# A change to a kernel

A Trainium2 kernel in Tile. Each change is traced through the code before it is run; then its result is given, and at the end why.

## The inputs

From the reference program:

~~~python
D_MODEL = 1024
BATCH = 1
SEQ = 512
DEPTH = 2
DA_HEADS = 4
DA_QK_DIM = 64
DA_V_DIM = 2 * DA_QK_DIM
DA_ROT_DIM = DA_QK_DIM // 4
ROPE_THETA = 500000.0
Q_BLOCK = 128
RET_HEADS = 4
RET_QK_DIM = 32
RET_V_DIM = 2 * RET_QK_DIM
RET_THETA = 10000.0
RET_CHUNK = 128
POOL_GROUPS = 4
POOL_DIM = 64
POOL_WINDOWS = (2, 4, 8, 16)
DA_WIDTH = DA_HEADS * DA_V_DIM
RET_WIDTH = RET_HEADS * RET_V_DIM
POOL_WIDTH = POOL_GROUPS * POOL_DIM
MIX_WIDTH = DA_WIDTH + RET_WIDTH + POOL_WIDTH
SPLIT_SIZES = (DA_HEADS * 2 * DA_QK_DIM, DA_HEADS * 2 * DA_QK_DIM, DA_WIDTH,
               RET_HEADS * RET_QK_DIM, RET_HEADS * RET_QK_DIM, RET_WIDTH, RET_WIDTH,
               POOL_WIDTH)
IN_WIDTH = 2560
D_FF = 2816
CONV_WIDTH = 3
EPS = 1e-6
N_META = 16
GRID_W = 64
GLA_HEADS = 4
GLA_DK = 64
GLA_DV = 128
GLA_KEY = GLA_HEADS * GLA_DK
GLA_VAL = GLA_HEADS * GLA_DV
GLA_RANK = 16
GLA_TAU = 16.0
CHUNK = 64
ATT_HEADS = 8
ATT_KV_HEADS = 2
HEAD_DIM = 64
ATT_Q = ATT_HEADS * HEAD_DIM
def setup_inputs(seed=0):
    out = dict(first_inputs(seed))
    for name, value in second_inputs(seed + 1).items():
        if name != "x":
            out[name + "_2"] = value
    return out
def setup_inputs(seed=0):
    import zlib
    import numpy as np
    out = dict(_drawn_inputs(seed))
    spreads = {}
    factors = {'meta_tokens_2': 3.312,
     'norm_gains_2': 4.562,
     'gla_b2_2': 5.688,
     'gla_gn_2': 8.0,
     'q_norm_2': 8.0,
     'k_norm_2': 8.0,
     'b_merge_2': 8.0,
     'final_norm_2': 2.731}
    for name, (base, spread) in spreads.items():
        noise = np.random.default_rng([zlib.crc32(name.encode()), seed]).standard_normal(out[name].shape)
        drawn = base * np.exp(spread * noise) if base else spread * noise
        out[name] = __import__('jax').numpy.asarray(drawn.astype(out[name].dtype))
    for name, factor in factors.items():
        out[name] = (out[name] * factor).astype(out[name].dtype)
    return out
~~~

## The kernel

This version passes the check below. Parts that the changes do not touch are left out, as marked.

~~~python
import math
from contextlib import ExitStack
import numpy as np
import concourse.bacc as bacc
import concourse.bass as bass
import concourse.tile as tile
from concourse import mybir
from concourse._compat import with_exitstack
from concourse.bass_utils import run_bass_kernel_spmd
F32 = mybir.dt.float32
F32R = mybir.dt.float32r
BF16 = mybir.dt.bfloat16
I32 = mybir.dt.int32
AF = mybir.ActivationFunctionType
ALU = mybir.AluOpType
AX = mybir.AxisListType
PSUM = bass.MemoryType.PSUM
D = 1024
NX = 512
NMETA = 16
T2 = NX + NMETA
NK = 8
DFF = 2816
NF = DFF // 128
L = 2
EPS = 1e-6
LAM_INIT = [0.8 - 0.6 * math.exp(-0.3 * l) for l in range(L)]
# ... lines 28 to 30 left out
SW16 = [(i + 16) % 32 for i in range(32)]
NSLOT = 63
FA = (1.5, 0.8), (1.5, 0.8)
FQ = 4.0, 4.0
LAG = 2
PO = ()
PR = 0
NO = 2
NR = 5
FRL = 1.5
FRN = 2.0
VG = 3
RG = 9
FG = (2.5, 1.0)
FR = 0.0
WB = {1024: {"raw": 3, "whi": 5, "wlo": 5}, 512: {"raw": 6, "sum": 4, "whi": 8, "wlo": 8}}
LEAD = 6
USES = {"p1": ("a",), "p2": ("b",), "p6": ("s2",), "p5": ("s1",), "p7": ("s3",), "p4": ("d",), "p3": ("s4",), "g": "ab", "u": "cd"}
ROUNDS = (8, 16, NF)
DIRECT = (0, 1), (3,)
ORD = "f A0 B0 C1 D1 f E2 F2 G3"
VQ = 1
UO = ((0, 1, 2, 3),) * 3 + ((3, 2, 1, 0),)
FD = (1.3, 1.3, 1.3, 1.3, 1.3, 1.3)
MID = 4
class Net:
    def __init__(self, ctx, tc, d):
        nc = self.nc = tc.nc
        self.tc = tc
        self.d = d
        self.n = 0
        self.xp = ctx.enter_context(tc.tile_pool(name="xp", bufs=1))
        self.cp = ctx.enter_context(tc.tile_pool(name="cp", bufs=1))
        self.sp = ctx.enter_context(tc.tile_pool(name="sp", bufs=NSLOT))
        self.mp = ctx.enter_context(tc.tile_pool(name="mp", bufs=24))
        self.qp = ctx.enter_context(tc.tile_pool(name="qp", bufs=8))
# ... lines 67 to 72 left out
        self.got = {}
        self.forms = None
        self.early = 3
        self.pinned = False
        self.last = {}
        self.cst = self.cp.tile([128, 144], F32, name="cst")
        self.v2 = self.cp.tile([128, 2 * V2 + 8], F32, name="v2")
        self.v1 = self.slot("v1")
        self.xt = [self.xp.tile([128, T2], F32, name=f"xt{k}") for k in range(NK)]
        nc.scalar.dma_start(self.v1[:, : 2 * V1], d["vec1"])
        nc.gpsimd.dma_start(self.cst, d["cst"])
        nc.scalar.dma_start(self.v2, d["vec2"])
        self.pre = []
# ... lines 86 to 89 left out
    def begin(self, srcs, T, g):
# ... lines 91 to 94 left out
        for k in range(0, NK, 2):
            for i, ((raw, _, _), s) in enumerate(zip(ws, srcs)):
                o = 128 * k % self.wu
                nc.sync.dma_start(raw[128 * k // self.wu][:, o : o + 256], s[:, 128 * k : 128 * k + 256])
                if i == 0:
                    nc.sync.dma_start(self.xt[k][:, :NX], self.d["x"][k])
            nc.sync.dma_start(self.xt[k + 1][:, :NX], self.d["x"][k + 1])
        for k in range(NK):
            nc.gpsimd.dma_start(self.xt[k][:, NX:T2], self.d["meta"][k])
# ... lines 104 to 116 left out
    def nm(self, s):
        self.n += 1
        return f"{s}_{self.n}"
    def slot(self, name, dt=F32):
        return self.sp.tile([128, T2], dt, tag="s", name=self.nm(name))
    def small(self, name, dt=F32):
        return self.mp.tile([128, 32], dt, tag="m", name=self.nm(name))
    def sq128(self, name):
        return self.qp.tile([128, 128], F32, tag="q", name=self.nm(name))
    def units(self, n):
        if n != self.wu:
            self.wstack.close()
            self.wu = n
            self.wp = self.wstack.enter_context(self.tc.tile_pool(name=f"wp{self.nm('u')}", bufs=1))
    def psum(self, block):
        if block == self.block:
            return
        self.pstack.close()
        self.block = block
        mk = lambda n, b: self.pstack.enter_context(self.tc.tile_pool(name=n, bufs=b, space=PSUM))
        if block == 1:
            self.psF, self.psA = mk("psF", 2), mk("psA", 4)
        else:
            self.psP = mk("psP", 3)
        self.psS = mk(f"psS{block}", 2)
    def P(self, name):
        return self.psP.tile([128, 2, 512], F32, tag="P", name=self.nm(name))
    def S(self, name):
        return self.psS.tile([128, 512], F32, tag="S", name=self.nm(name))
    def F(self, name):
        return self.psF.tile([128, 512], F32, tag="F", name=self.nm(name))
    def A(self, name):
        return self.psA.tile([128, 512], F32, tag="A", name=self.nm(name))
    @staticmethod
    def flat(p):
        return p.rearrange("p a b -> p (a b)")[:, 256 : 256 + T2]
    def fill(self, us):
        while us > 0:
            c = next(self.filler, None)
            if c is None:
                return
            us -= c
    def need(self, *keys):
        for k in keys:
            while k not in self.got:
                if next(self.filler, None) is None and k not in self.got:
                    raise KeyError(k)
        r = [self.got.pop(k) for k in keys]
        return r if len(r) > 1 else r[0]
    def drain(self):
        for _ in self.filler:
            pass
    def table(self, f, r):
        self.nc.scalar.activation(self.small("tab")[:1, :1], r[:1, :1], f, scale=0.0)
    def wload(self, src):
        if self.pre:
            return self.pre.pop(0)
        w = []
        for c in range(0, src.shape[-1], self.wu):
            n = min(self.wu, src.shape[-1] - c)
            raw, hi, lo = (self.wtile(t) for t in ("raw", "whi", "wlo"))
            self.nc.sync.dma_start(raw[:, :n], src[:, c : c + n])
            self.wsplit(raw, hi, lo, slice(0, n))
            w.append((hi, lo))
        return tuple(zip(*w))
    def wtiles(self):
        return tuple([self.wtile(t) for _ in range(1024 // self.wu)] for t in ("raw", "whi", "wlo"))
    def wtile(self, n):
        dt = F32 if n in ("raw", "sum") else F32R
        return self.wp.tile([128, self.wu], dt, tag=n, name=self.nm(n), bufs=WB[self.wu][n])
    def wcol(self, w, c, n):
        u, o = c // self.wu, c % self.wu
        return w[u][:, o : o + n]
    def wsplit(self, raw, hi, lo, c):
        h = self.nc.scalar.activation(hi[:, c], raw[:, c], AF.Copy)
        l = self.nc.vector.tensor_tensor(out=lo[:, c], in0=raw[:, c], in1=hi[:, c], op=ALU.subtract)
        return h, l
    def split(self, a, name):
        nc = self.nc
        T = a.shape[-1]
        h = self.slot(name + "h", F32R)
        l = self.slot(name + "l", F32R)
        nc.scalar.activation(h[:, :T], a, AF.Copy)
        nc.vector.tensor_tensor(out=l[:, :T], in0=a, in1=h[:, :T], op=ALU.subtract)
        return h, l
    def mm(self, *a, **k):
        i = self.nc.tensor.matmul(*a, **k)
        if self.pinned:
            self.tc.keep_in_program_order(i)
    def queue(self, key, i):
        if key in self.last:
            self.tc.add_manual_dep(
                i.ins, self.last[key], mybir.DependencyInfo(mybir.DependencyClass.NoSync, mybir.DependencyReason.DATA),
                reason="queue",
            )
        self.last[key] = i.ins.name
    def mm3(self, ps, w, wc, xs, T, first, last, M=128, halves=(0, 1)):
        wh, wl = w
        xh, xl = xs
        whole = T == NX and len(halves) == 2
        for i, (a, b) in enumerate(((wh, xh), (wh, xl), (wl, xh))):
            st, sp = first and i == 0, last and i == 2
# ... lines 219 to 229 left out
    def outs(self, n, T, name="g", tag=None):
        if self.block == 1:
            ps = [(tag or self.A)(name) for _ in range(n)]
            return [(p, p) for p in ps]
        ps = [self.P(name) for _ in range(n)]
        return [(p[:, 0, :], p[:, 0, :]) if T == NX else (p, self.flat(p)) for p in ps]
    def group(self, srcs, xs, T, ps, halves=((0, 1),), r=None):
        ws = [self.wload(c) for c in srcs]
        rb = None
        for hv in halves:
            for k in range(NK):
                for w, o in zip(ws, ps):
                    self.mm3(o[0], w, k * 128, xs[k], T, k == 0, k == NK - 1, halves=hv)
                if r is not None and hv is halves[-1] and k == MID:
                    rb = self.stats2(r, T)
        return rb
    def job(self, key, srcs, xs, T, evac, M=128):
        us = (6 * 0.113 if T == T2 else 3 * 0.216)
        res = []
        for i, src in enumerate(srcs):
            w = self.wload(src)
            p = self.outs(1, T, tag=self.block == 1 and self.F)[0]
            for k in range(NK):
                self.mm3(p[0], w, k * M, xs[k], T, k == 0, k == NK - 1, M)
                yield us
            res.append(evac(i, p[1]))
        self.got[key] = res[0] if len(res) == 1 else res
    def xsplit(self, k, g, c=slice(0, NX), dst=None):
        if g is None:
            return None
        nc = self.nc
        x = self.xt[k][:, c]
        h, l = dst or (self.slot("xh", F32R), self.slot("xl", F32R))
        nc.scalar.activation(h[:, c], x, AF.Copy, scale=g)
        nc.vector.scalar_tensor_tensor(out=l[:, c], in0=x, scalar=g, in1=h[:, c], op0=ALU.mult, op1=ALU.subtract)
        return h, l
    def sumsq(self, k, src, c):
        nc = self.nc
        if k == 0:
            if c.start == 0:
                self.acc = self.slot("acc")
            nc.scalar.activation(self.acc[:, c], src, AF.Square)
        else:
            sq = self.slot("sq")
            nc.scalar.activation(sq[:, c], src, AF.Square)
            nc.vector.tensor_tensor(out=self.acc[:, c], in0=self.acc[:, c], in1=sq[:, c], op=ALU.add)
    def finish(self, k, T, g):
        c = slice(0, T)
        r = self.xsplit(k, g(k), c)
        self.sumsq(k, self.xt[k][:, c], c)
        if self.forms is not None and NK // 2 <= k < NK // 2 + self.early:
            self.form(k - NK // 2, T, g)
        return r
    def form(self, k, T, g):
        nc = self.nc
        a, b = slice(0, T // 2), slice(T // 2, T)
        x1, x2 = self.xt[k], self.xt[k + NK // 2]
        g1, g2 = g(k), g(k + NK // 2)
        t, u, v = self.slot("tt"), self.slot("tu"), self.slot("tv")
        stt = lambda o, i, s, j: nc.vector.scalar_tensor_tensor(
            out=o, in0=i, scalar=s, in1=j, op0=ALU.mult, op1=ALU.subtract
        )
        nc.scalar.activation(t[:, a], x1[:, a], AF.Copy, scale=g1)
        stt(u[:, a], x1[:, b], g1, t[:, a])
        stt(v[:, a], x2[:, b], g2, u[:, a])
        nc.vector.tensor_tensor(out=u[:, b], in0=v[:, a], in1=t[:, a], op=ALU.subtract)
        stt(v[:, b], x2[:, a], g2, v[:, a])
        self.forms.append((self.split(u[:, :T], "fu"), self.split(v[:, :T], "fv")))
    def compact(self, sq, blocks, col, ps, off=0, stride=1):
        nc = self.nc
        w = col.shape[-1]
        for b in blocks:
            n = 128 if b < 4 else NMETA
            c = off + b * stride
            nc.tensor.matmul(ps[:n, c : c + w], lhsT=sq[:, b * 128 : b * 128 + n], rhs=col, start=True, stop=True)
    def rsqrt(self, ps, blocks, w, f=None, scale=None):
        nc = self.nc
        meta = 4 in blocks
        a0, n = w * blocks[0], w * (blocks[-1] + 1)
        m0 = 4 * w
        t = self.small("rs_t")
        if meta:
            nc.gpsimd.memset(t[:, m0:n], 1.0)
        parts = [(128, blocks[0], min(blocks[-1] + 1, 4))] + ([(NMETA, 4, 5)] if meta else [])
        for p, b0, b1 in parts:
            o, i = t[:p, w * b0 : w * b1], ps[:p, w * b0 : w * b1]
            if f is not None:
                ft = f[:p, b0:b1].unsqueeze(2).to_broadcast([p, b1 - b0, w])
                o3, i3 = (v.rearrange("p (b w) -> p b w", w=w) for v in (o, i))
                nc.vector.tensor_tensor(out=o3, in0=i3, in1=ft, op=ALU.mult)
                i = o
            if scale is None:
                nc.vector.tensor_scalar(out=o, in0=i, scalar1=EPS, scalar2=None, op0=ALU.add)
            else:
                nc.vector.tensor_scalar(out=o, in0=i, scalar1=scale, scalar2=EPS, op0=ALU.mult, op1=ALU.add)
        ty = self.small("rs_y")
        t, y, a, b = t[:, a0:n], ty[:, a0:n], self.small("rs_a")[:, a0:n], self.small("rs_b")[:, a0:n]
# ... lines 327 to 329 left out
        nc.vector.tensor_scalar(
            out=y.bitcast(I32), in0=a.bitcast(I32), scalar1=-1, scalar2=0x5F3759DF, op0=ALU.mult, op1=ALU.add
        )
        nc.vector.tensor_tensor(out=a, in0=y, in1=y, op=ALU.mult)
        nc.vector.tensor_tensor(out=a, in0=a, in1=t, op=ALU.mult)
        nc.vector.scalar_tensor_tensor(out=b, in0=a, scalar=-10.0 / 3, in1=a, op0=ALU.add, op1=ALU.mult)
        nc.vector.scalar_tensor_tensor(out=y, in0=b, scalar=5.0, in1=y, op0=ALU.add, op1=ALU.mult)
        nc.vector.scalar_tensor_tensor(out=a, in0=y, scalar=-0.5 * 0.375**3, in1=y, op0=ALU.mult, op1=ALU.mult)
        nc.vector.tensor_tensor(out=a, in0=a, in1=t, op=ALU.mult)
        i = nc.vector.scalar_tensor_tensor(out=y, in0=a, scalar=1.5 * 0.375, in1=y, op0=ALU.add, op1=ALU.mult)
        self.chain = i.ins.name
        return ty
# ... lines 342 to 354 left out
    def bc_ps(self, T):
        return self.S("bc") if T == NX else self.flat(self.P("bc"))
    def stats(self, T):
        ps = self.S("ssq")
        bl = range(4 if T == NX else 5)
        self.compact(self.acc, bl, self.c1024, ps)
        return self.rsqrt(ps, bl, 1)
    def stats2(self, r, T):
        rb = self.slot("rbc")
        for bl in (range(4),) if T == NX else (range(4), (4,)):
            bc = self.S("bc")
            t0 = 128 * bl[0]
            n = min(T - t0, NX)
            self.bcast(r, bl, bc, base=t0)
            self.nc.scalar.copy(rb[:, t0 : t0 + n], bc[:, :n])
        return rb
    def mul_r(self, ps, rb, name):
        T = ps.shape[-1]
        t = self.slot(name)
        self.nc.vector.tensor_tensor(out=t[:, :T], in0=ps, in1=rb[:, :T], op=ALU.mult)
        return t
    def rope(self, t, C, Sn, mask, T, name, pool=None):
        nc = self.nc
        s = self.slot(name + "s")
        nc.vector.stream_shuffle(out=s[:, :T], in_=t[:, :T], mask=mask)
        o = self.slot(name)
        (pool or nc.vector).tensor_tensor(out=o[:, :T], in0=t[:, :T], in1=C[:, :T], op=ALU.mult)
        nc.vector.tensor_tensor(out=s[:, :T], in0=s[:, :T], in1=Sn[:, :T], op=ALU.mult)
        nc.vector.tensor_tensor(out=o[:, :T], in0=o[:, :T], in1=s[:, :T], op=ALU.add)
        return o
    def load(self, name, src, n):
        t = self.slot(name)
        self.nc.gpsimd.dma_start(t[: src.shape[0], :n], src)
        return t
    def c1(self, l, off):
        return lambda k: self.v1[:, l * V1 + off + k : l * V1 + off + k + 1]
    def evac_y(self, m, ps, c, gcol, y=None):
        nc = self.nc
        y = y or self.slot("y")
        self.sumsq(m, ps, c)
        nc.scalar.activation(y[:, c], ps, AF.Copy, scale=gcol(m))
        return y
    def out1(self, srcs, ks, ins, ys, gcol, next_g, tn):
# ... lines 398 to 401 left out
        H = (slice(0, 256), slice(256, NX))
# ... lines 403 to 434 left out
    def mixer1(self, l, xs):
        nc, d = self.nc, self.d
        wi = d["w_in"]
        T = NX
        B4 = range(4)
        V = slice(0, NX)
# ... lines 441 to 482 left out
        def job_u1():
            w = self.wload(wi[l, 5])
            p = self.A("u1")
            for k in range(NK):
                self.mm3(p, w, k * 128, xs[k], T, k == 0, k == NK - 1)
                yield 0.65
            self.got["u1"] = p
        def evac_g(i, p):
            g = self.mul_r(p, rb, "gr")
            nc.scalar.activation(g[:, V], g[:, V], AF.Silu)
            return g
# ... lines 494 to 511 left out
        PE_ = lambda m: nc.gpsimd if m in PO else nc.vector
# ... lines 513 to 533 left out
        def jobs():
            yield from job_u1()
            yield from job_vr()
            for h in range(5):
                if h == VG:
                    yield from self.job("g", [wi[l, 2], wi[l, 3]], xs, T, evac_g)
                if h == VQ:
                    yield from job_vda()
                if h == 4:
                    break
                yield from self.job(("qk", h), [wi[l, 6 + 2 * h], wi[l, 7 + 2 * h]], xs, T, evac_qk)
# ... lines 545 to 572 left out
        def pool_out(i, pl):
            py = self.S("py")
            nc.tensor.matmul(py, lhsT=pw[:, 128 * i : 128 * i + 128], rhs=pl[:, V], start=True, stop=True)
            yp = self.slot("yp")
            nc.scalar.activation(yp[:, V], py, AF.Copy, scale=self.c1(l, 35)(i))
            return self.split(yp[:, V], "op")
# ... lines 579 to 644 left out
        def ret_gate():
            gs = self.need("g")
            for i, os in enumerate(o_ret):
                nc.vector.tensor_tensor(out=os[:, V], in0=os[:, V], in1=gs[i][:, V], op=ALU.mult)
                o_ret[i] = mixl[4 + i] = self.split(os[:, V], "ore")
        mbf = self.cp.tile([128, 128], BF16, name=self.nm("mbf"), tag="mbf")
        ibf = self.cp.tile([128, 128], BF16, name=self.nm("ibf"), tag="ibf")
# ... lines 652 to 674 left out
        worder = [6, 7, 4, 5, 0, 1, 2, 3]
        def s1(h, i):
            if i == UO[h][0]:
                qk[h] = self.need(("qk", h))
# ... lines 679 to 693 left out
        def sB(h, i, st, scs):
# ... lines 695 to 712 left out
            return p[0]
        def s2(h, i, p):
            n = 128 * (i + 1)
            tr = self.S("dtr")
            for j in range(i + 1):
                nc.tensor.transpose(tr[:, 128 * j : 128 * j + 128], p[:, 128 * j : 128 * j + 128], self.ident)
            return tr
        def sD(h, i, tr):
            n = 128 * (i + 1)
            at = self.slot("dat")
            nc.scalar.copy(at[:, :n], tr[:, :n])
            return at
        od = {}
        def s3(h, i, at):
            if i == UO[h][0]:
                od[h] = self.S("od"), self.small("dss")
            o, ss = od[h]
            c = slice(128 * i, 128 * i + 128)
            for j in range(i + 1):
                nc.tensor.matmul(
                    o[:, c], lhsT=at[:, 128 * j : 128 * j + 128], rhs=vda[j][:, 128 * h : 128 * h + 128],
                    start=j == 0, stop=j == i,
                )
        def s4(h, i):
            o, ss = od[h]
            sq = self.sq128("dsq")
# ... lines 739 to 752 left out
        def fin2(os):
            tr = self.S("dto")
            for b in B4:
                c = slice(128 * b, 128 * b + 128)
                nc.tensor.transpose(tr[:, c], os[:, c], self.ident)
            h, l = self.slot("odh", F32R), self.slot("odl", F32R)
            g = nlam[:, 1:2]
            nc.scalar.activation(h[:, V], tr, AF.Copy, scale=g)
            nc.vector.scalar_tensor_tensor(
                out=l[:, V], in0=tr, scalar=g, in1=h[:, V], op0=ALU.mult, op1=ALU.subtract
            )
            o_da.append((h, l))
        mixl = {6: o_pool[0], 7: o_pool[1]}
        wouts = {}
        def wo_group(ms, tag):
            p = self.outs(len(ms), T, "wo", tag)
            w = [self.wload(d["w_out"][l, m]) for m in ms]
            wouts[ms] = (p, w)
            for n, k in enumerate(worder[:7]):
                while len(o_da) <= k if k < 4 else k not in mixl:
                    yield 1e9
                src = o_da[k] if k < 4 else mixl[k]
                for j in range(len(ms)):
                    self.mm3(p[j][0], w[j], 128 * k, src, T, n == 0, False)
                    yield 0.65
        def tail_jobs(t):
            yield from t
            yield from wo_group((0, 1), self.F)
        self.filler = tail_jobs(self.filler)
        q4 = []
        N = 16
# ... lines 784 to 816 left out
        for _ in wo_group((2, 3), self.A):
# ... lines 818 to 835 left out
    def mlp1(self, l, xs, next_g, tn):
        nc, d = self.nc, self.d
        V = slice(0, NX)
# ... lines 839 to 842 left out
        def conv(m):
            cs = []
            for c, u in zip((m, m + NF), pend[m]):
                o = self.slot("cc")
                nc.scalar.activation(o[:, V], u[:, 16:T2], AF.Identity, scale=w2(c), bias=cb(c))
                for s, w in ((15, w1), (14, w0)):
                    nc.vector.scalar_tensor_tensor(
                        out=o[:, V], in0=u[:, s : s + NX], scalar=w(c), in1=o[:, V], op0=ALU.mult, op1=ALU.add
                    )
                cs.append(o)
            nc.scalar.activation(cs[0][:, V], cs[0][:, V], AF.Gelu_apprx_tanh)
            nc.vector.tensor_tensor(out=cs[1][:, V], in0=cs[0][:, V], in1=cs[1][:, V], op=ALU.mult)
            acts.append(self.split(cs[1][:, V], "ca"))
        self.psum(1)
        for m in range(NF):
            if m == 0:
                p4 = self.outs(4, NX, "up")
                p2 = self.outs(2, NX, "up", self.F)
                r = self.stats(NX)
                src = [up[l, i // 2 + NF * (i % 2)] for i in range(6)]
                self.group(src[:4], xs, NX, p4, halves=((0,), (1,)))
                self.group(src[4:5], xs, NX, p2[:1])
                rb = self.group(src[5:], xs, NX, p2[1:], r=r)
            if m < 3:
                ps = (p4 + p2)[2 * m : 2 * m + 2]
            else:
                ps = self.outs(2, NX, "up")
# ... lines 870 to 872 left out
            for p in ps:
                u = self.slot("cu")
                nc.gpsimd.memset(u[:, 14:16], 0.0)
                nc.vector.tensor_tensor(out=u[:, 16:T2], in0=p[1], in1=rb[:, V], op=ALU.mult)
                us.append(u)
# ... lines 878 to 883 left out
        gcol = self.c1(l, 24)
        srcs = lambda m: d["w_down"][l, m]
        for m in range(NK - 1):
            p = self.outs(1, NX, "dn")[0]
            self.down(srcs(m), acts, NX, p)
            ys.append(self.evac_y(m, p[1], V, gcol))
        return self.out1(
            [[srcs(NK - 1)]], [(0, 128 * k, k) for k in range(NF)], acts, ys, gcol, next_g, tn
        )
    def down(self, src, acts, T, p):
        n = len(acts)
        for k in range(n):
            if 128 * k % self.wu == 0:
                w = self.wload(src[:, 128 * k : min(128 * k + self.wu, 128 * n)])
            self.mm3(p[0], w, 128 * k % self.wu, acts[k], T, k == 0, k == n - 1)
    def c2(self, l, off):
        return lambda k: self.v2[:, l * V2 + off + k : l * V2 + off + k + 1]
    def parts_of(self, gsrc, usrc):
        nc = self.nc
        t = {}
        def get(n):
            if n in t:
                return t[n]
            if n in "abcd":
                h = slice(512 * (n in "bd"), 512 * (n in "bd") + 512)
                t[n] = self.wtile("raw")
                self.queue("raw", nc.sync.dma_start(t[n], (gsrc if n in "ab" else usrc)[:, h]))
            else:
                i, j = {"s1": "cd", "s2": ("s1", "a"), "s3": "ac", "s4": ("b", "s2")}[n]
                i, j = get(i), get(j)
                t[n] = self.wtile("sum")
                op = ALU.add if n == "s1" else ALU.subtract
                self.queue("sum", nc.vector.tensor_tensor(out=t[n], in0=i, in1=j, op=op))
            return t[n]
        def parts(n):
            h, l = self.wtile("whi"), self.wtile("wlo")
            ih, il = self.wsplit(get(n), h, l, slice(0, 512))
            self.queue("whi", ih)
            self.queue("wlo", il)
            return h, l
        return parts
    def prod(self, o, w, xs, c, first):
        for k in range(NK // 2):
            l = slice(128 * k, 128 * k + 128)
            for i, (a, b) in enumerate(((0, 0), (0, 1), (1, 0))):
                self.mm(
                    o, lhsT=w[a][:, l], rhs=xs[k][b][:, c], start=first and k == 0 and i == 0,
                    stop=k == NK // 2 - 1 and i == 2, skip_group_check=not first,
                )
    def whole(self, i, xs, T, rb, act):
        ps = {}
        def one(o):
            def go(w, kd):
                p = self.outs(1, T, "gu")[0]
                w = tuple(zip(*w))
                for k in range(NK):
                    self.mm3(p[0], w, k * 128, xs[k], T, k == 0, k == NK - 1)
                ps[o] = self.mul_r(p[1], rb, "fg") if o == "g" else p[1]
                if o == "u":
                    act(i, ps["g"], ps["u"], False)
            return go
        return {"g": one("g"), "u": one("u")}
    def strassen(self, i, xs, T, rb, act):
        nc = self.nc
        h = T // 2
        a, b = slice(0, h), slice(h, T)
        x1, x2 = xs[: NK // 2], xs[NK // 2 :]
        f1, f2 = zip(*self.forms)
        s, u = self.slot("fg"), self.slot("fu")
        tt = lambda o, i, j, op: nc.vector.tensor_tensor(out=o, in0=i, in1=j, op=op)
        bank = lambda kd, n: self.P(n)[:, 0, :h] if kd == "P" else self.S(n)[:, :h]
        ps = {}
        def p1(w, kd):
            Y = ps["Y"] = bank(kd, "y")
            self.prod(Y, w[0], x1, a, True)
            nc.scalar.copy(s[:, a], Y)
        def p2(w, kd):
            X = bank(kd, "x")
            self.prod(X, w[0], x2, a, True)
            tt(s[:, a], X, s[:, a], ALU.add)
        def p6(w, kd):
            self.prod(ps["Y"], w[0], f2, a, False)
            nc.scalar.copy(s[:, b], ps["Y"])
        def p5(w, kd):
            Z = ps["Z"] = bank(kd, "z")
            self.prod(Z, w[0], f1, a, True)
        def p7(w, kd):
            self.prod(ps["Y"], w[0], f1, b, False)
            nc.scalar.copy(u[:, b], ps["Y"])
            tt(u[:, b], ps["Z"], u[:, b], ALU.add)
        def p4(w, kd):
            self.prod(ps["Y"], w[0], f2, b, False)
            nc.scalar.copy(u[:, a], ps["Y"])
        def p3(w, kd):
            self.prod(ps["Z"], w[0], x2, b, False)
            tt(s[:, b], ps["Z"], s[:, b], ALU.add)
            act(i, s, u[:, :T], True)
        return {"p1": p1, "p2": p2, "p6": p6, "p5": p5, "p7": p7, "p4": p4, "p3": p3}
    @staticmethod
    def product_order(kinds):
        LAT = 24
        need = {"p6": ("p1",), "p5": ("p1",), "p7": ("p6", "p5"), "p4": ("p7",), "p3": ("p7",), "p2": ("p1",)}
        takes = {"p1": "PS", "p5": "SP", "p2": "SP", "g": "P", "u": "P"}
        frees = {"p4": "p1", "p3": "p5", "p2": "p2", "g": "g", "u": "u"}
        left = [(m, o) for m, kd in enumerate(kinds) for o in (("p1", "p2", "p6", "p5", "p7", "p4", "p3") if kd == "7" else ("g", "u"))]
        end, out, t = {}, [], 0
        pool, has = {"P": [0] * 3, "S": [0] * 2}, {}
        inf = 10**9
        while left:
            first = left[0][0]
            best = None
            for m, o in left:
                if m > first + 1:
                    break
                if any((m, d) not in end for d in need.get(o, ())):
                    continue
                at = max([t] + [end[m, d] + (0 if (d, o) in (("p1", "p2"), ("p1", "p5"), ("p5", "p7")) else LAT) for d in need.get(o, ())])
                kd = None
                if o in takes:
                    at, _, kd = min((max(at, min(pool[q])), j, q) for j, q in enumerate(takes[o]))
                    if at >= inf:
                        continue
                if best is None or at < best[0]:
                    best = (at, m, o, kd)
            at, m, o, kd = best
            t = at + (48 if o in ("g", "u") else 12)
            end[m, o] = t
            left.remove((m, o))
            if kd:
                j = pool[kd].index(min(pool[kd]))
                pool[kd][j] = inf
                has[m, o] = kd, j
            if o in frees:
                q, j = has[m, frees[o]]
                pool[q][j] = t + LAT
            out.append((m, o, kd))
        return out
    def ffn2(self, l, f, xs, g, next_g, out=None):
        nc, d = self.nc, self.d
        T = NX if (l, f) == (L - 1, 1) else T2
# ... lines 1024 to 1030 left out
        if (l, f) == (0, 0):
            r = self.stats(T)
            for n in (3,) + (1,) * (NR - 3):
                ps = self.outs(n, T, "gu")
                o = len(done)
                last = o + n == NR
                hv = ((0,), (1,)) if n > 1 else ((0, 1),)
                rb = self.group(srcs[o : o + n], xs, T, ps, halves=hv, r=r if last else None)
                for p in ps:
                    if last:
                        done.append(self.mul_r(p[1], rb, "fg")[:, :T])
                        continue
                    t = self.slot("gur")
                    nc.scalar.copy(t[:, :T], p[1])
                    done.append(t[:, :T])
                for _ in range(2 * (n > 1) + (n == 1 and not last)):
                    self.form(len(self.forms), T, g)
        def act(i, s, u, scale):
            if scale:
                nc.vector.tensor_tensor(out=s[:, :T], in0=s[:, :T], in1=rb[:, :T], op=ALU.mult)
            nc.scalar.activation(s[:, :T], s[:, :T], AF.Silu)
            nc.vector.tensor_tensor(out=s[:, :T], in0=s[:, :T], in1=u, op=ALU.mult)
            acts[i] = self.split(s[:, :T], "fa")
        new = []
        seven = lambda m: not (m in DIRECT[bool(done)] or done[2 * m : 2 * m + 2])
        def forms(n=NK // 2):
            for _ in range(min(n, NK // 2 - len(self.forms))):
                self.form(len(self.forms), T, g)
        ahead = [2 * m for m in range(2)] if not done else [4, 0, 2]
        m0 = 0
        for m1 in ROUNDS:
            ms = list(range(m0, m1))
            if ahead and not done:
                po = self.outs(3, T, "gu")
                r = self.stats(T)
                rb = self.group(srcs[:3], xs, T, po, r=r)
                done_ = [p[1] for p in po]
            for o in ahead:
                ps = (done or done_)[o : o + 2]
                if len(ps) == 1:
                    p = self.outs(1, T, "gu")
                    self.group([srcs[o + 1]], xs, T, p)
                    ps = ps + [p[0][1]]
                gt = ps[0] if o == 4 else self.mul_r(ps[0], rb, "fg")
                if not done:
                    act(o // 2, gt, ps[1], False)
                forms(1 + (o == 0) - (o == 4))
                if done:
                    act(o // 2, gt, ps[1], False)
                ms = ms[1:]
            if ahead:
                self.last["wlo"] = self.last["sum"] = self.chain
            ahead = ()
            forms()
            self.pinned = True
            get, w, do = {}, {}, {}
            order = self.product_order(["7" if seven(m) else "2" for m in ms])
            for n in range(len(order) + LEAD):
                if n < len(order):
                    i, o, _ = order[n]
                    if i not in get:
                        get[i] = self.parts_of(srcs[2 * ms[i]], srcs[2 * ms[i] + 1])
                    w[i, o] = [get[i](p) for p in USES[o]]
                if n >= LEAD:
                    i, o, kd = order[n - LEAD]
                    m = ms[i]
                    if i not in do:
                        f = self.strassen if seven(m) else self.whole
                        do[i] = f(m - m0, xs, T, rb, act)
                    do[i][o](w.pop((i, o)), kd)
            self.pinned = False
            fin = m1 == NF
            if fin:
                self.forms, self.early = self.next_forms, 2
            dsrc = lambda i: dw[i][:, 128 * m0 : 128 * m1]
            for i in range(NK - 2 if fin and out is not None else NK):
                p = self.outs(1, T, "dn")[0]
                self.down(dsrc(i), acts, T, p)
# ... lines 1109 to 1112 left out
                )
                nc.vector.tensor_tensor(out=xv, in0=t[:, :T], in1=xv, op=ALU.add)
                if fin:
                    new.append(self.finish(i, T, next_g))
            if fin and out is not None:
                self.ending(out, [self.wload(dsrc(i)) for i in (NK - 2, NK - 1)], acts, rb)
            acts.clear()
            m0 = m1
        return new
    def ending(self, out, ws, acts, rf):
        nc = self.nc
        ps = [[self.outs(1, NX, "dn")[0][0] for _ in ws], [self.outs(1, NX, "dn")[0][0], self.S("dl")]]
        n = len(acts)
        bcs = []
        for hf in range(2):
            c = slice(256 * hf, 256 * hf + 256)
            bl = (2 * hf, 2 * hf + 1)
            for m, p, w in zip((NK - 2, NK - 1), ps[hf], ws):
# ... lines 1131 to 1136 left out
                )
                nc.vector.tensor_tensor(out=xv, in0=t[:, c], in1=xv, op=ALU.add)
                self.sumsq(m, xv, c)
            pss = self.S("ssq")
            self.compact(self.acc, bl, self.c1024, pss)
            bc = self.S("bc")
            self.bcast(self.rsqrt(pss, bl, 1), bl, bc)
# ... lines 1144 to 1148 left out
    def finals(self, out, rb, c):
        nc = self.nc
        for k in range(NK):
            y = self.slot("fy")
            nc.vector.scalar_tensor_tensor(
                out=y[:, c], in0=self.xt[k][:, c], scalar=self.v2[:, 2 * V2 + k : 2 * V2 + k + 1],
                in1=rb[:, c], op0=ALU.mult, op1=ALU.mult,
            )
            (nc.sync if k % 2 else nc.scalar).dma_start(out[k][:, c], y[:, c])
    def mixer2(self, l, xs, next_g):
        nc, d = self.nc, self.d
        last = l == L - 1
        T = T2
        TO = NX if last else T2
        B5 = range(5)
        BO = range(4 if last else 5)
        self.psum(2)
        w2 = d["w_in2"]
        PERM = lambda b: (128, b * 128) if b < 4 else (NMETA, NX)
# ... lines 1168 to 1182 left out
        def to_tok(t, blocks):
            p = self.P("tt")
            for b in blocks:
                n, t0 = PERM(b)
                o = p[:, 0, t0 : t0 + 128] if b < 4 else p[:n, 1, :128]
                nc.tensor.transpose(o, t[:, t0 : t0 + n], self.ident)
            return p
        va = [self.slot("va") for _ in range(4)]
        vam = self.slot("vam")
        def evac_t(name):
            return lambda i, p: self.mul_r(p, rb, name)
        def evac_raw(i, p):
            t = self.slot("qx")
            nc.scalar.copy(t, p)
            return t
        def evac_lr(i, p):
            lr = self.slot("lr")
            nc.vector.tensor_tensor(out=lr[:32], in0=p[:32], in1=rb[:32], op=ALU.mult)
            nc.gpsimd.memset(lr[32:33, :], 1.0)
            return lr
        def put_v(h, t):
            p = to_tok(t, B5)
            for b in range(4):
                nc.scalar.copy(va[b][:, 128 * h : 128 * h + 128], p[:, 0, 128 * b : 128 * b + 128])
            nc.scalar.copy(vam[:NMETA, 128 * h : 128 * h + 128], p[:NMETA, 1, :128])
        def gate(i, m):
            g = self.need(("g", i, m))
            nc.scalar.activation(g[:, :TO], g[:, :TO], AF.Sigmoid, bias=self.c2(l, 32 + 8 * i)(m))
            return g
# ... lines 1212 to 1243 left out
        def qk_norm(t, name):
            sq = self.slot("qsq")
            nc.scalar.activation(sq, t, AF.Square)
            vs = self.S("qva")
            self.compact(sq, B5, self.hm64, vs, 0, 2)
            rv = self.rsqrt(vs, B5, 2, r2)
            for p, b0, b1 in ((128, 0, 4), (NMETA, 4, 5)):
                o = rv[:p, 2 * b0 : 2 * b1].rearrange("p (b w) -> p b w", w=2)
                nc.vector.tensor_tensor(
                    out=o, in0=o, in1=r[:p, b0:b1].unsqueeze(2).to_broadcast([p, b1 - b0, 2]), op=ALU.mult
                )
            return rv
        def q_ready(j, t):
            rv = qk_norm(t, "q")
            sc = self.small("qsc")
            nc.vector.tensor_scalar(out=sc[:, 0:8], in0=rv[:, 0:8], scalar1=0.125, scalar2=None, op0=ALU.mult)
            nc.vector.tensor_scalar(out=sc[:, 8:16], in0=rv[:, 0:8], scalar1=-0.125, scalar2=None, op0=ALU.mult)
            q = self.rope(t, qc, qs, SW16, T, "qxr")
            if not last:
                bc = self.S("bcm")
                self.bcast(rv, (4,), bc, heads=2, base=NX)
                nc.vector.tensor_tensor(out=mq32[:, 16 * j : 16 * j + 16], in0=q[:, NX:T2], in1=bc[:, :NMETA], op=ALU.mult)
            return q, sc
# ... lines 1267 to 1298 left out
        def q_stack(q):
            res = []
            for hf in range(2):
                a, o = slice(64 * hf, 64 * hf + 64), slice(64 - 64 * hf, 128 - 64 * hf)
                s = self.slot("qst", F32R)
                nc.scalar.activation(s[a], q[a], AF.Copy)
                nc.vector.tensor_tensor(out=s[o], in0=q[a], in1=s[a], op=ALU.subtract)
                res.append(s)
            return res
        def s1(sc, terms):
            for jj, kc in ((0, slice(0, 256)), (1, slice(256, T2))):
                o = sc[:, 0, 256:512] if jj == 0 else sc[:, 1, 0 : T2 - 256]
                ops = [(q, kk) for q, hf in terms for kk in kst[hf]]
                for i, (q, kk) in enumerate(ops):
                    nc.tensor.matmul(o, lhsT=q, rhs=kk[:, kc], start=i == 0, stop=i == len(ops) - 1)
        def softmax(sc, scale, nscale):
            st = self.small("st")
            f = self.flat(sc)
            nc.vector.reduce_max(out=st[:, 0:1], in_=f, axis=AX.X)
            nc.vector.tensor_scalar(out=st[:, 1:2], in0=st[:, 0:1], scalar1=nscale, scalar2=None, op0=ALU.mult)
            p = self.slot("pp")
            nc.scalar.activation(p, f, AF.Exp, scale=scale, bias=st[:, 1:2], accum_out=st[:, 2:3])
            nc.vector.reciprocal(out=st[:, 3:4], in_=st[:, 2:3])
            nc.vector.tensor_scalar_mul(p, p, st[:, 3:4])
            return sc, p
        def s2(sc, p):
            tr = self.S("ptr")
            for b in range(4):
                nc.tensor.transpose(tr[:, 128 * b : 128 * b + 128], p[:, 128 * b : 128 * b + 128], self.ident)
            trm = sc[:NMETA, 1, 384:512]
            nc.tensor.transpose(trm, p[:, NX:T2], self.ident)
            pt, ptm = self.slot("pt"), self.sq128("ptm")
            nc.scalar.copy(pt[:, :NX], tr)
            nc.scalar.copy(ptm[:NMETA, :], trm)
            return pt, ptm
        def s3(o, ptp, n=128):
            for b in range(5):
                for hf in range(2):
                    a = slice(64 * hf, 64 * hf + 64)
                    pt, ptm = ptp[hf]
                    c = slice(0, 128) if n == 128 else a
                    lh = vb[:, 128 * b + 64 * hf : 128 * b + 64 * hf + 64] if b < 4 else vbm[:NMETA, a]
                    rh = pt[:, 128 * b + c.start : 128 * b + c.stop] if b < 4 else ptm[:NMETA, c]
                    nc.tensor.matmul(o[a], lhsT=lh, rhs=rh, start=b == 0, stop=b == 4)
        o_b = []
        def evac_o(j, o):
            h, lo = self.slot("obh", F32R), self.slot("obl", F32R)
            nc.scalar.activation(h[:, :NX], o, AF.Copy)
            nc.vector.tensor_tensor(out=lo[:, :NX], in0=o, in1=h[:, :NX], op=ALU.subtract)
            o_b.append((h, lo))
# ... lines 1349 to 1351 left out
        N = len(units)
# ... lines 1353 to 1408 left out
        gt, ab = [], []
# ... lines 1410 to 1432 left out
        def v_of(b, h):
            return va[b][:, 128 * h : 128 * h + 128] if b < 4 else vam[:NMETA, 128 * h : 128 * h + 128]
        qd, kd, sm = {}, {}, {}
        seqs = [[4, 0, 1, 2, 3], [3, 2, 1, 0] if last else [3, 2, 1, 0, 4]]
        def g1(f, dr):
            ap = self.P("ga")
            af = ap.rearrange("p a b -> p (a b)")
# ... lines 1440 to 1461 left out
            return f, dr, em
        def g2(f, dr, em):
            bl = sorted(seqs[dr][:-1])
            tk, tkm = self.slot("kt"), None
# ... lines 1466 to 1515 left out
        for b in BO:
# ... lines 1517 to 1528 left out
            for dr in range(2):
                A = self.slot("A")
# ... lines 1531 to 1619 left out
    def final(self, out):
        self.finals(out, self.stats2(self.stats(NX), NX), slice(0, NX))
ALL = ("m1", 0), ("f1", 0), ("m1", 1), ("f1", 1), ("f2", 0, 0), ("m2", 0), ("f2", 0, 1), ("f2", 1, 0), ("m2", 1), ("f2", 1, 1), ("end",)
# ... lines 1623 to 1666 left out
def fcol(v):
    return np.ascontiguousarray(np.asarray(v).reshape(-1, 128).T)
def chunks(w):
    *b, K, M = w.shape
    nb = len(b)
    w = w.reshape(*b, K // 128, 128, M // 128, 128)
    w = w.transpose(*range(nb), nb + 2, nb + 1, nb, nb + 3)
    return np.ascontiguousarray(w.reshape(*b, M // 128, 128, K))
def constants():
# ... lines 1676 to 1688 left out
    def table(rot, width, theta, reps):
        inv = f(theta) ** (-np.arange(0, rot, 2, dtype=f) / f(rot))
        ang = (pos[:, None] * inv[None, :].astype(f)).astype(f)
        cs, sn = np.cos(ang).astype(f).T, np.sin(ang).astype(f).T
        h = rot // 2
        C = np.ones((width, NX), f)
        S = np.zeros((width, NX), f)
        C[:h], C[h:rot] = cs, cs
        S[:h], S[h:rot] = -sn, sn
        return np.stack([np.tile(C, (reps, 1)), np.tile(S, (reps, 1))])
# ... lines 1699 to 1716 left out
    colp = np.tile(np.arange(64), NX // 64).astype(f)
    C = np.ones((64, T2), f)
    S = np.zeros((64, T2), f)
# ... lines 1720 to 1724 left out
    c["rope_ax"] = np.stack([np.tile(C, (2, 1)), np.tile(S, (2, 1))])
# ... lines 1726 to 1810 left out
def kernel(**inputs):
    arrays = layout(inputs)
    nc = bacc.Bacc("TRN2", target_bir_lowering=False, num_devices=1)
    d = {
        n: nc.dram_tensor(n, v.shape, mybir.dt.from_np(v.dtype), kind="ExternalInput").ap()
        for n, v in arrays.items()
    }
    out = nc.dram_tensor("out", (NK, 128, NX), F32, kind="ExternalOutput").ap()
# ... lines 1819 to 1825 left out
~~~

## The check

Each version is built for the chip and then run in the instruction-level simulator with its race detector on. The run must end, and the outputs must be finite and agree with the reference within bounds. A version can fail by a data race, a semaphore race, a deadlock, NaN or inf, wrong values, a read of memory that it has not written, or a refusal by the build. The simulator fills memory that was never written with NaN and refuses most reads of bytes that still belong to an earlier tile. Tile gives a tile its slot at its first write; tiles of one tag take their slots in the order in which the code first writes them, while other ready work may be reordered; a deadlock over slots is found when the kernel is built. The race detector takes semaphore waits and drains, with what follows from them, as order. Queue order serves between TensorE's matmuls and transposes, except in the row-tile case below; on another engine it does not order a compute instruction's write after an earlier compute instruction's read, whatever the distance. It also counts as data races, when nothing orders them, two engines on one PSUM bank and 32-partition quadrant, reads included; two matmuls from different row tiles of one tiling mode into one bank and quadrant; and two Pool instructions in which different Q7 cores both read or both write the same 16 partitions, the cores being counted from each operand's start partition. A wait on an engine's compute instruction covers its earlier compute instructions. Most reads of SBUF or PSUM bytes last written under another tensor's name are refused, padding included.

## Change 1, to the kernel above

~~~diff
--- before.py
+++ after.py
@@ -43,9 +43,10 @@
 RG = 9
 FG = (2.5, 1.0)
 FR = 0.0
-WB = {1024: {"raw": 3, "whi": 5, "wlo": 5}, 512: {"raw": 6, "sum": 4, "whi": 8, "wlo": 8}}
+WB = {1024: {"raw": 3, "whi": 5, "wlo": 5}, 512: {"raw": 6, "sum": 4, "acc": 2, "whi": 7, "wlo": 7}}
 LEAD = 6
-USES = {"p1": ("a",), "p2": ("b",), "p6": ("s2",), "p5": ("s1",), "p7": ("s3",), "p4": ("d",), "p3": ("s4",), "g": "ab", "u": "cd"}
+AHEAD = 5
+USES = {"p1": ("a",), "p2": ("b",), "p6": ("t2",), "p5": ("t1",), "p7": ("t4",), "p4": ("d",), "p3": ("t3",), "g": "ab", "u": "cd"}
 ROUNDS = (8, 16, NF)
 DIRECT = (0, 1), (3,)
 ORD = "f A0 B0 C1 D1 f E2 F2 G3"
@@ -182,7 +183,7 @@
     def wtiles(self):
         return tuple([self.wtile(t) for _ in range(1024 // self.wu)] for t in ("raw", "whi", "wlo"))
     def wtile(self, n):
-        dt = F32 if n in ("raw", "sum") else F32R
+        dt = F32 if n in ("raw", "sum", "acc") else F32R
         return self.wp.tile([128, self.wu], dt, tag=n, name=self.nm(n), bufs=WB[self.wu][n])
     def wcol(self, w, c, n):
         u, o = c // self.wu, c % self.wu
@@ -286,15 +287,18 @@
         x1, x2 = self.xt[k], self.xt[k + NK // 2]
         g1, g2 = g(k), g(k + NK // 2)
         t, u, v = self.slot("tt"), self.slot("tu"), self.slot("tv")
-        stt = lambda o, i, s, j: nc.vector.scalar_tensor_tensor(
-            out=o, in0=i, scalar=s, in1=j, op0=ALU.mult, op1=ALU.subtract
+        stt = lambda o, i, s, j, op=ALU.subtract: nc.vector.scalar_tensor_tensor(
+            out=o, in0=i, scalar=s, in1=j, op0=ALU.mult, op1=op
         )
-        nc.scalar.activation(t[:, a], x1[:, a], AF.Copy, scale=g1)
-        stt(u[:, a], x1[:, b], g1, t[:, a])
-        stt(v[:, a], x2[:, b], g2, u[:, a])
-        nc.vector.tensor_tensor(out=u[:, b], in0=v[:, a], in1=t[:, a], op=ALU.subtract)
+        nc.scalar.activation(t[:, a], x1[:, b], AF.Copy, scale=g1)
+        stt(u[:, a], x1[:, a], g1, t[:, a])
+        stt(u[:, b], x2[:, b], g2, t[:, a])
+        stt(v[:, a], x1[:, a], g1, u[:, b], ALU.add)
         stt(v[:, b], x2[:, a], g2, v[:, a])
-        self.forms.append((self.split(u[:, :T], "fu"), self.split(v[:, :T], "fv")))
+        h, l = self.slot("fvh", F32R), self.slot("fvl", F32R)
+        nc.scalar.activation(h[:, :T], v[:, :T], AF.Copy, scale=-1.0)
+        stt(l[:, :T], v[:, :T], -1.0, h[:, :T])
+        self.forms.append((self.split(u[:, :T], "fu"), (h, l)))
     def compact(self, sq, blocks, col, ps, off=0, stride=1):
         nc = self.nc
         w = col.shape[-1]
@@ -901,19 +905,23 @@
     def parts_of(self, gsrc, usrc):
         nc = self.nc
         t = {}
+        src = {n: (gsrc if n in "ab" else usrc)[:, 512 * (n in "bd") : 512 * (n in "bd") + 512] for n in "abcd"}
+        of = {"t1": "cd", "t2": ("t1", "a"), "t3": ("t2", "b")}
+        def ahead(n):
+            if n in of:
+                for x in of[n]:
+                    ahead(x)
+            elif n not in t:
+                t[n] = self.wtile("acc" if n == "t4" else "raw")
+                self.queue("raw", nc.sync.dma_start(t[n], src["a" if n == "t4" else n]))
+                if n == "t4":
+                    nc.gpsimd.dma_start(t[n], src["c"], accum_op=ALU.add)
         def get(n):
-            if n in t:
-                return t[n]
-            if n in "abcd":
-                h = slice(512 * (n in "bd"), 512 * (n in "bd") + 512)
-                t[n] = self.wtile("raw")
-                self.queue("raw", nc.sync.dma_start(t[n], (gsrc if n in "ab" else usrc)[:, h]))
-            else:
-                i, j = {"s1": "cd", "s2": ("s1", "a"), "s3": "ac", "s4": ("b", "s2")}[n]
-                i, j = get(i), get(j)
+            ahead(n)
+            if n not in t:
+                i, j = (get(x) for x in of[n])
                 t[n] = self.wtile("sum")
-                op = ALU.add if n == "s1" else ALU.subtract
-                self.queue("sum", nc.vector.tensor_tensor(out=t[n], in0=i, in1=j, op=op))
+                self.queue("sum", nc.vector.tensor_tensor(out=t[n], in0=i, in1=j, op=ALU.add))
             return t[n]
         def parts(n):
             h, l = self.wtile("whi"), self.wtile("wlo")
@@ -921,7 +929,7 @@
             self.queue("whi", ih)
             self.queue("wlo", il)
             return h, l
-        return parts
+        return parts, ahead
     def prod(self, o, w, xs, c, first):
         for k in range(NK // 2):
             l = slice(128 * k, 128 * k + 128)
@@ -1049,7 +1057,10 @@
             if scale:
                 nc.vector.tensor_tensor(out=s[:, :T], in0=s[:, :T], in1=rb[:, :T], op=ALU.mult)
             nc.scalar.activation(s[:, :T], s[:, :T], AF.Silu)
-            nc.vector.tensor_tensor(out=s[:, :T], in0=s[:, :T], in1=u, op=ALU.mult)
+            if scale:
+                nc.vector.scalar_tensor_tensor(out=s[:, :T], in0=u, scalar=-1.0, in1=s[:, :T], op0=ALU.mult, op1=ALU.mult)
+            else:
+                nc.vector.tensor_tensor(out=s[:, :T], in0=s[:, :T], in1=u, op=ALU.mult)
             acts[i] = self.split(s[:, :T], "fa")
         new = []
         seven = lambda m: not (m in DIRECT[bool(done)] or done[2 * m : 2 * m + 2])
@@ -1085,12 +1096,16 @@
             self.pinned = True
             get, w, do = {}, {}, {}
             order = self.product_order(["7" if seven(m) else "2" for m in ms])
-            for n in range(len(order) + LEAD):
-                if n < len(order):
-                    i, o, _ = order[n]
+            for n in range(-AHEAD, len(order) + LEAD):
+                if n + AHEAD < len(order):
+                    i, o, _ = order[n + AHEAD]
                     if i not in get:
                         get[i] = self.parts_of(srcs[2 * ms[i]], srcs[2 * ms[i] + 1])
-                    w[i, o] = [get[i](p) for p in USES[o]]
+                    if o == "p7":
+                        get[i][1]("t4")
+                if 0 <= n < len(order):
+                    i, o, _ = order[n]
+                    w[i, o] = [get[i][0](p) for p in USES[o]]
                 if n >= LEAD:
                     i, o, kd = order[n - LEAD]
                     m = ms[i]
~~~

### Trace

1. The diff in order.
   - `WB[512]`: `whi` and `wlo` drop from 8 to 7, and a new tag `acc` gets 2 buffers. `AHEAD = 5` is new. `USES` names t1..t4 in place of s1..s4.
   - `wtile`: `acc` is F32.
   - `form`: other contents for `t[:, a]` and `u[:, a]`; `u[:, b]` and `v[:, a]` are computed another way. The second split is written out with scale -1.0.
   - `parts_of`: a table `src`, the sums `of`, and a function `ahead` that loads raw tiles. `ahead` also builds t4 with a sync DMA plus a GpSimd DMA with `accum_op=ALU.add`. The function now returns a pair.
   - `act`: a factor -1.0 when `scale` is true.
   - Product loop: runs from -5, and prefetches t4 five entries early.

2. Weight pool space. Old: 6+4+8+8 = 26 tiles of 512 fp32 (2048 bytes). New: 6+4+2+7+7 = 26. The total is unchanged at 53248 bytes per partition.

3. Algebra of the old forms. Write a, b for the gate halves, c, d for the up halves, and w = x2b - x1b.
   - Old f1 = (x1b - x1a, w) and f2 = (w + x1a, x2a - w - x1a).
   - Old weights: s1 = c+d, s2 = c+d-a, s3 = a-c, s4 = b-s2.
   - Replacing c by -c and d by -d gives s1 = -(c+d), s2 = -(c+d+a), s3 = a+c, s4 = a+b+c+d.
   - Those are -t1, -t2, t4 and t3. The operands for p5 (f1 a), p6 (f2 a) and p4 (f2 b) must then be negated; p7 (f1 b) and p3 (x2 b) stay.

4. Do the new forms supply exactly those signs?
   - `t[:, a]` = g1·x1b. `stt(u[:, a], x1[:, a], g1, t[:, a])` gives x1a - x1b, which is the negated f1 a.
   - `stt(u[:, b], x2[:, b], g2, t[:, a])` gives w, so p7 keeps its operand.
   - `stt(v[:, a], x1[:, a], g1, u[:, b], ALU.add)` gives w + x1a; `v[:, b]` is x2a minus that.
   - `scale=-1.0` and `stt(l, v, -1.0, h)` give h = round(-v), l = -v - h, so both halves of f2 are negated.
   - Gate half b: Y + Z + t3·x2b, where Y = a·x1a - t2(w+x1a) and Z = t1(x1a - x1b). The x1a terms are a - t2 + t1 = 0. The w terms are -t2. Adding t3·x2b = (t2+b)x2b and -t1·x1b leaves t2·x1b - t1·x1b + b·x2b = a·x1b + b·x2b. Correct.
   - Up half b: Y + t4·w + Z = a·x1a - t2·w - t2·x1a + t4·w + t1·x1a - t1·x1b = -d·w - (c+d)x1b = -(d·x2b + c·x1b). It is negated as intended.
   - Up half a: Y after p7 plus d(w + x1a - x2a) = -(c·x1a + d·x2a). Negated too.

5. Is the sign removed exactly where it arises? `act(i, s, u[:, :T], True)` comes only from `strassen`, and that branch multiplies by -1.0. `whole` and the direct units pass False and compute a plain product on unnegated results. In the True branch u is an SBUF slot whose halves p7 (b) and p4 (a) write. p4 may come after p3 in the order, which would let `act` read u too early. `frees` does not order them: p4 and p3 both need only p7. This choice depends on the greedy order, which the diff leaves alone: `best` takes the first on ties, p4 precedes p3 in the list, and both become ready at the same time, so p4 comes out first. The order is the one from before.

6. Bytes of the forms. t is written over 0..T/2 only and read only there. u[a], u[b], v[a], v[b] are all written before the splits read [:, :T]. Slots per form remain 3 + 4 = 7. With T = 528, each half is 264 columns. The operands are SBUF fp32 or fp32r, on ScalarE and VectorE, as in `xsplit`.

7. `parts_of` by hand, one unit in the order p1, p2, p6, p5, p7.
   - p1: `get("a")` calls `ahead("a")`, which loads gsrc[:, 0:512] into `raw`.
   - p2 loads b, gsrc[:, 512:1024].
   - p6: `ahead("t2")` descends to t1, loads c and d, and finds a present. `get(t1)` writes a `sum` tile, then t2 writes a second.
   - p5 finds t1. p7 finds t4, which was prefetched. p4 uses d. p3 uses t3 = t2 + b.
   - The `of` branch reloads no leaf, because `elif n not in t` guards each one. No name is read without a writer.

8. The accumulate into `acc`. `nc.sync.dma_start(t[n], a)` writes 128×512 fp32, then `nc.gpsimd.dma_start(t[n], src["c"], accum_op=ALU.add)` writes the same bytes. Could the second start before the first lands? The Trainium skill warns that an accumulating DMA next to another write of the same bytes loses data unless the completion semaphore is awaited. Both name one tile and Tile tracks write after write, so the GpSimd issue carries the wait for the sync DMA. The `wsplit` readers on ScalarE and VectorE wait for the accumulate, the last writer. The engine is legal: the skill ties accumulation to SWDGE, issued from GpSimd. Source and destination are both fp32, so there is no cast, and every destination element is named once.

9. `acc` slots. t4 is requested at entry n+5 and read at entry n, so six consecutive entries can hold live t4 tiles. Could three fit? `product_order` offers units first and first+1 only, so unit m+2 starts after unit m is finished. From p7(m) come p4(m), p3(m), then p1, p6, p5 and p7 of m+2: at least six places later, even with none of m+1 between. In code, at step n, `ahead` for n+5 runs before `parts` of n. With p7(m) at position q and p7(m+2) at q+6 or later, the request comes at step q+1 or later, after the read at step q. Two buffers suffice.

10. Queue order and deadlock. The sync chain `raw` now places acc(a) up to five entries early. Acc(a) waits only for an `acc` release by a `wsplit` at an earlier entry, and the raw loads for that entry are earlier in the chain. The GpSimd DMA is in no manual chain. No dependency points backwards.

11. `raw` and `sum` lifetimes. a and c now end at t2 and t1 instead of s3. The worst overlap is b, d of unit m with a, b, c, d of m+1 = 6, which equals the buffers. For `sum`: t2, t3 of m and t1, t2 of m+1 = 4, which also fits.

12. `whi` and `wlo` with 7. At step n, entries n-6..n are live: seven single tiles, an exact fit. A `g` or `u` entry takes two, so the window can need eight or nine. Does that lock? A tile takes its slot at first write, and the copy then waits for the matmuls of an older entry. Those matmuls depend on copies earlier in the chain, and pinned TensorE order follows the same entry order. The copy is merely later. The widest printed group at this unit size is three sources, two tiles each: 6. Group sizes inside `out1` and parts of `mixer2` are left out.

13. Loop bounds. `range(-5, len+6)`: n = -5 handles order[0], n = 0 order[5]. `get[i]` exists before `get[i][0]` is called at `0 <= n`. The last step n = len+5 executes order[len-1]. Every entry is split once and multiplied once. Tuple indexing matches `return parts, ahead`.

14. Weighing. The signs agree in all four quadrants, the pool total is equal, and slot counts hold. The riskiest new access is the accumulating DMA into `acc`; naming the same tile `t[n]` in both DMAs closes it, since Tile orders them. What remains open is hidden use of eight `whi` tiles elsewhere, which would surface as a deadlock. The forecast is a pass.

Verdict before the run: it passes the check (chance of passing: 82 in 100).

### Result

The version passed the check. It also gave the right result on a Trainium2 chip.

## Why change 1 passed

A near version deadlocked:

~~~text
DeadlockException: Deadlock detected!
Tile sum_2172_11550 (needed by I-11551, InstTensorTensor from kernel.py::924) is waiting for a slot of tag 'sum' of pool 'wpu_1967' (bufs=3); all of that tag's slots are held by sum_2142_11395, sum_2164_11505, sum_2165_11507.
Tile raw_2204_11830 (needed by I-11833, InstDMACopy from kernel.py::179) is waiting for a slot of tag 'raw' of pool 'wpu_1967' (bufs=6); all of that tag's slots are held by raw_2129_11331, raw_2159_11482, raw_2163_11503, raw_2193_11736, raw_2196_11766, raw_2201_11800.
If the tiles on a line above must be live at the same time, raise bufs= for their tag or give some of them another tag.
[cut]
~~~

From that version to this one:

~~~diff
--- before.py
+++ after.py
@@ -44,5 +44,5 @@
 FG = (2.5, 1.0)
 FR = 0.0
-WB = {1024: {"raw": 3, "whi": 5, "wlo": 5}, 512: {"raw": 6, "sum": 3, "acc": 3, "whi": 7, "wlo": 7}}
+WB = {1024: {"raw": 3, "whi": 5, "wlo": 5}, 512: {"raw": 6, "sum": 4, "acc": 2, "whi": 7, "wlo": 7}}
 LEAD = 6
 AHEAD = 5
~~~

The count that the near version missed is that of the `sum` tag. In `get`, a p6 that comes before p5 writes t1 and t2; t1 is last read by the `wsplit` for p5, while t2 must survive until p3 builds t3 from `"t3": ("t2", "b")`. `product_order` interleaves units m and m+1. When unit m reaches p3 after p6 of m+1 and before p5 of m+1, t2 of m, t1 and t2 of m+1, and the new t3 are live together: four tiles.

`"sum": 4` holds them. The near version had `"sum": 3, "acc": 3` and stopped on `sum_2172_11550`, needed by the `InstTensorTensor` I-11551. The holders were `sum_2142_11395`, `sum_2164_11505` and `sum_2165_11507`. They are likely t2 of the older unit and the adjacent pair t1, t2 of the newer. The first is freed only by the waiting add itself. The newer t1 waits for the split of p5, which `self.queue("whi", ih)` and `self.queue("wlo", il)` keep in code order behind the split of t3. The newer t2 waits for the add that builds its own unit's t3, which the `"sum"` queue in `get` keeps behind the waiting add. The `raw` line, whose waiter is an `InstDMACopy`, is likely a consequence.

Moving one buffer from `acc` costs nothing: t4 of at most two units is live. The deciding rule, from the code and the message, is that tiles live together need as many buffers. The near version built no program.

The trace in hindsight. The forecast was right. Step 11 decided it, with "t2, t3 of m and t1, t2 of m+1 = 4", the same four tiles that the near version's three buffers could not hold. Step 9's two `acc` tiles also recount. 

Step 14 named the accumulating DMA as the riskiest access; the near run shows the `sum` count was the closer edge. Step 12 left group sizes in `out1` and `mixer2` open, since those lines are left out. The build now settles that seven `whi` and `wlo` buffers suffice, and the chip run settles the result there.

To carry over. When buffers are moved between tags in an interleaved product schedule, count for each tag the tiles of adjacent units that are live together, including the source and destination of a sum still to be written, and check which queued readers must run before a slot is freed.
